# Attention probabilities regrouped by high/low part with both heads interleaved, retimed softmax and evacuation order, paired V tiles per PSUM bank, earlier pool-weight load

A Trainium2 kernel in Tile, reviewed for correctness before it was run.

## The reference

~~~python
import math
import jax, jax.numpy as jnp
from jax import lax
import numpy as np
D_MODEL = 1024
BATCH = 1
SEQ = 1024
DEPTH = 1
CHUNK = 64
D_MIX = D_MODEL
POOL_W = D_MIX // 2
POOL_WINDOWS = (2, 4, 8, 16)
N_POOL = len(POOL_WINDOWS)
POOL_GROUP = POOL_W // N_POOL
ATT_W = D_MIX - POOL_W
N_HEADS = 8
HEAD_DIM = ATT_W // N_HEADS
LEFT_CHUNKS = 8
BAND = (LEFT_CHUNKS + 1) * CHUNK
MAX_REL = 128
N_REL = 2 * MAX_REL + 1
D_FF = 2816
CONV_K = 3
PLE_DIM = 256
IN_COLS = POOL_W + 3 * ATT_W
EPS = 1e-6
kernel_name = "hybrid_pool_chunkattn_convffn_ple"
def rmsnorm(x, g):
    xf = x.astype(jnp.float32)
    y = xf * lax.rsqrt(jnp.mean(xf * xf, axis=-1, keepdims=True) + EPS)
    return (y * g.astype(jnp.float32)).astype(x.dtype)
def pool_mixer(u, w, b, scale):
    B, S, _ = u.shape
    ug = u.reshape(B, S, N_POOL, POOL_GROUP).astype(jnp.float32)
    cs = jnp.cumsum(ug, axis=1)
    cs = jnp.concatenate([jnp.zeros_like(cs[:, :1]), cs], axis=1)
    t = jnp.arange(S)
    pooled = []
    for gi, win in enumerate(POOL_WINDOWS):
        start = jnp.maximum(t + 1 - win, 0)
        cnt = (t + 1 - start).astype(jnp.float32)
        s = cs[:, t + 1, gi] - cs[:, start, gi]
        pooled.append(s / cnt[None, :, None])
    y = (jnp.stack(pooled, axis=2) - ug).astype(u.dtype)
    y = jnp.einsum('bsgc,gcd->bsgd', y, w) + b.reshape(N_POOL, POOL_GROUP)
    return y.reshape(B, S, POOL_W) * scale
def _rel_index():
    i = np.arange(CHUNK)[:, None]
    j = np.arange(BAND)[None, :]
    dist = i + LEFT_CHUNKS * CHUNK - j
    return (np.clip(dist, -MAX_REL, MAX_REL) + MAX_REL).astype(np.int32)
def chunk_attention(q, k, v, rel_bias):
    B, S, H, Dh = q.shape
    nc = S // CHUNK
    pad = LEFT_CHUNKS * CHUNK
    kp = jnp.pad(k, ((0, 0), (pad, 0), (0, 0), (0, 0)))
    vp = jnp.pad(v, ((0, 0), (pad, 0), (0, 0), (0, 0)))
    bias = rel_bias.astype(jnp.float32)[:, _rel_index()]
    qc = q.reshape(B, nc, CHUNK, H, Dh).transpose(1, 0, 2, 3, 4)
    scale = 1.0 / math.sqrt(Dh)
    band_pos = jnp.arange(BAND)
    def one_chunk(args):
        c, qb = args
        kb = lax.dynamic_slice_in_dim(kp, c * CHUNK, BAND, axis=1)
        vb = lax.dynamic_slice_in_dim(vp, c * CHUNK, BAND, axis=1)
        s = jnp.einsum('bqhd,bkhd->bhqk', qb, kb).astype(jnp.float32) * scale + bias
        valid = band_pos + c * CHUNK >= pad
        s = jnp.where(valid[None, None, None, :], s, -jnp.inf)
        pr = jax.nn.softmax(s, axis=-1).astype(vb.dtype)
        return jnp.einsum('bhqk,bkhd->bqhd', pr, vb)
    out = lax.map(one_chunk, (jnp.arange(nc), qc))
    return out.transpose(1, 0, 2, 3, 4).reshape(B, S, H * Dh)
def causal_dwconv(h, w, b):
    S = h.shape[1]
    hp = jnp.pad(h, ((0, 0), (CONV_K - 1, 0), (0, 0)))
    y = hp[:, 0:S] * w[0]
    for kk in range(1, CONV_K):
        y = y + hp[:, kk:kk + S] * w[kk]
    return y + b
def setup_inputs(seed: int = 0) -> dict:
    key = jax.random.key(seed)
    ks = jax.random.split(key, 20)
    f32 = jnp.float32
    nrm = lambda k, shape, s: (jax.random.normal(k, shape, f32) * s).astype(f32)
    return {
        "x": nrm(ks[0], (BATCH, SEQ, D_MODEL), 1.0),
        "p": nrm(ks[1], (DEPTH, BATCH, SEQ, PLE_DIM), 1.0),
        "norm_mix_g": 1.0 + nrm(ks[2], (DEPTH, D_MODEL), 0.02),
        "w_in": nrm(ks[3], (DEPTH, D_MODEL, IN_COLS), D_MODEL ** -0.5),
        "pool_w": nrm(ks[4], (DEPTH, N_POOL, POOL_GROUP, POOL_GROUP), POOL_GROUP ** -0.5),
        "pool_b": nrm(ks[5], (DEPTH, POOL_W), 0.01),
        "pool_scale": 1.0 + nrm(ks[6], (DEPTH, POOL_W), 0.1),
        "rel_bias": nrm(ks[7], (DEPTH, N_HEADS, N_REL), 0.5),
        "w_out": nrm(ks[8], (DEPTH, D_MIX, D_MODEL), 0.5 * D_MIX ** -0.5),
        "norm_ffn_g": 1.0 + nrm(ks[9], (DEPTH, D_MODEL), 0.02),
        "w_up": nrm(ks[10], (DEPTH, D_MODEL, 2 * D_FF), D_MODEL ** -0.5),
        "conv_w": nrm(ks[11], (DEPTH, CONV_K, D_FF), CONV_K ** -0.5),
        "conv_b": nrm(ks[12], (DEPTH, D_FF), 0.01),
        "w_down": nrm(ks[13], (DEPTH, D_FF, D_MODEL), 0.5 * D_FF ** -0.5),
        "norm_ple_g": 1.0 + nrm(ks[14], (DEPTH, D_MODEL), 0.02),
        "w_ple_gate": nrm(ks[15], (DEPTH, D_MODEL, D_MODEL), D_MODEL ** -0.5),
        "b_ple_gate": nrm(ks[16], (DEPTH, D_MODEL), 0.01),
        "w_ple": nrm(ks[17], (DEPTH, PLE_DIM, D_MODEL), 0.5 * PLE_DIM ** -0.5),
        "final_g": 1.0 + nrm(ks[18], (D_MODEL,), 0.02),
    }
def reference(x, p, norm_mix_g, w_in, pool_w, pool_b, pool_scale, rel_bias, w_out,
              norm_ffn_g, w_up, conv_w, conv_b, w_down, norm_ple_g, w_ple_gate,
              b_ple_gate, w_ple, final_g):
    B, S, _ = x.shape
    h = x
    for i in range(DEPTH):
        hn = rmsnorm(h, norm_mix_g[i])
        z = hn @ w_in[i]
        u = z[..., :POOL_W]
        q, k, v = jnp.split(z[..., POOL_W:], 3, axis=-1)
        q = q.reshape(B, S, N_HEADS, HEAD_DIM)
        k = k.reshape(B, S, N_HEADS, HEAD_DIM)
        v = v.reshape(B, S, N_HEADS, HEAD_DIM)
        a = pool_mixer(u, pool_w[i], pool_b[i], pool_scale[i])
        o = chunk_attention(q, k, v, rel_bias[i])
        h = h + jnp.concatenate([a, o], axis=-1) @ w_out[i]
        hn = rmsnorm(h, norm_ffn_g[i])
        up = hn @ w_up[i]
        gt, val = up[..., :D_FF], up[..., D_FF:]
        gt = causal_dwconv(gt, conv_w[i], conv_b[i])
        h = h + (jax.nn.gelu(gt, approximate=False) * val) @ w_down[i]
        hn = rmsnorm(h, norm_ple_g[i])
        gate = jax.nn.sigmoid(hn @ w_ple_gate[i] + b_ple_gate[i])
        h = h + gate * (p[i] @ w_ple[i])
    return rmsnorm(h, final_g)
_drawn_inputs = setup_inputs
def setup_inputs(seed=0):
    import zlib
    import numpy as np
    out = dict(_drawn_inputs(seed))
    spreads = {}
    factors = {'norm_mix_g': 8.0,
     'pool_b': 42.288,
     'rel_bias': 3.711,
     'norm_ffn_g': 6.795,
     'conv_b': 39.396,
     'norm_ple_g': 64.0,
     'b_ple_gate': 64.0,
     'final_g': 8.423,
     'p': 2.801,
     'w_ple_gate': 4.211,
     'w_ple': 2.81}
    for name, (base, spread) in spreads.items():
        noise = np.random.default_rng([zlib.crc32(name.encode()), seed]).standard_normal(out[name].shape)
        drawn = base * np.exp(spread * noise) if base else spread * noise
        out[name] = __import__('jax').numpy.asarray(drawn.astype(out[name].dtype))
    for name, factor in factors.items():
        out[name] = (out[name] * factor).astype(out[name].dtype)
    return out
~~~

## The kernel before

This version passed the check below.

Parts that the change does not touch are left out, as marked.

~~~python
import numpy as np
import concourse.bass as bass
import concourse.tile as tile
from concourse import mybir
F32 = mybir.dt.float32
F32R = mybir.dt.float32r
AF = mybir.ActivationFunctionType
ALU = mybir.AluOpType
P = 128
SEQ = 1024
D = 1024
KT = D // P
NTOK = SEQ // P
N_HEADS = 8
HD = 64
BANDT = 5
FF = 2816
NF = FF // P
PLE = 256
MAX_REL = 128
WINDOWS = (2, 4, 8, 16)
HIST = 16
EPS = 1e-6
BIG = 3.0e38
C_GMIX = 0
C_CW = C_GMIX + KT
C_CB = C_CW + 3 * NF
C_PB = C_CB + NF
C_PS = C_PB + 4
C_GF = C_PS + 4
C_GP = C_GF + KT
C_BG = C_GP + KT
C_GL = C_BG + KT
NVEC = C_GL + KT
FORMS = {
# ... lines 36 to 43 left out
DOWN_W = {1: ((0, 0),), 2: ((0, 1),), 5: ((1, 0), (1, 1)), 4: ((1, 1),), 6: ((0, 0),), 7: ((1, 0), (0, 0)), 3: ((0, 1),)}
DOWN_A = {1: ((0, 0),), 2: ((1, 0),), 5: ((0, 0), (0, 1)), 4: ((1, 0), (0, 0), (0, 1), (1, 1)), 6: ((1, 1),),
          7: ((0, 1), (1, 1)), 3: ((1, 1),)}
DOWN_ORDER = (1, 2, 5, 4, 6, 7, 3)
GROWING_W, GROWING_A, NEGATIVE = (5, 6, 3), (5, 6), (2, 4, 7)
OUT_ORDER = (4, 5, 6, 7, 0, 1, 2, 3)
ROOM = (5.5, 5.5, 6, 5.5, 7, 5.5, 7)
STEP = 0.68
LATER = 8
DRAIN = 9
WARM = 8
AHEAD = 60
UNITS = [(c, ts) for c in range(N_HEADS // 2) for ts in [(0, 1)] + [(t,) for t in range(2, NTOK)]]
NU = len(UNITS)
PER = NU // (N_HEADS // 2)
def key_tiles(u):
    return sum(min(t + 1, BANDT) for t in UNITS[u][1]) if 0 <= u < NU else 0
def trunk(tc, xT, pT, vecs, w_qk0, w_in, w_v, bias, counts, pool_w, w_out, w_up, w_down,
          w_gate, w_ple, out):
    nc = tc.nc
    act, dve, pe, pool, sp = nc.scalar, nc.vector, nc.tensor, nc.gpsimd, nc.sync
    with tc.tile_pool(name="sb", bufs=1) as sb, \
            tc.tile_pool(name="ps", bufs=1, space=bass.MemoryType.PSUM) as pp, \
            tc.manual_schedule(engines={mybir.EngineType.PE}):
        vec = sb.tile([P, NVEC], F32, name="vec")
        small = sb.tile([P, 88], F32, name="small")
        R = sb.tile([P, 32768], F32R, name="R")
        F = sb.tile([P, 15488], F32, name="F")
        ident = sb.tile([P, P], F32, name="ident")
        PS = pp.tile([P, 8, 512], F32, name="PS")
        b_pool = tc.tile_pool(name="b1", bufs=1)
        B = b_pool.__enter__().tile([P, 8192], F32R, name="B")
        KW = 256
# ... lines 77 to 80 left out
        def f(kb, n):
            return F[:, int(kb * KW):int(kb * KW) + n]
        def rv(ap):
            return ap.bitcast(F32)
        def mm3(ps, ahi, alo, bhi, blo, first, last, more=False):
            pe.matmul(ps, ahi, bhi, start=first, stop=False, skip_group_check=more)
            pe.matmul(ps, ahi, blo, start=False, stop=False, skip_group_check=more)
            pe.matmul(ps, alo, bhi, start=False, stop=last, skip_group_check=more)
        def split(src, hi, lo, pinned=False):
            both = (act.activation(hi, src, AF.Copy),
                    dve.tensor_tensor(lo, src, rv(hi), ALU.subtract))
            if pinned:
                for i in both:
                    tc.keep_in_program_order(i)
        mhalf = small[:, 0:1]
        pool.memset(mhalf, -0.5)
        pool.memset(ident, 0.0)
        pool.affine_select(out=ident, in_=ident, compare_op=ALU.not_equal, fill=1.0, base=0,
                           pattern=[[-1, P]], channel_multiplier=1)
        act.activation(small[:, 1:2], mhalf, AF.Exp)
        rstd_tok = small[:, 8:16]
        st = [small[:, b:b + 3] for b in (24, 27, 30, 33, 56, 59, 62, 66)]
        cnt = small[:, 40:56]
        xh = [r(32 * h, 8192) for h in range(2)]
        XTH = [a[:, 0:4096].rearrange("p (k t) -> p k t", k=KT) for a in xh]
        XTL = [a[:, 4096:8192].rearrange("p (k t) -> p k t", k=KT) for a in xh]
        V = r(64, 8192).rearrange("p (k h c) -> p k h c", k=NTOK, h=N_HEADS)
        Q = [r(96 + 4 * x, 1024) for x in range(2)]
        K = [[r(104 + 8 * s + 4 * x, 1024) for x in range(2)] for s in range(2)]
        wring = [(r(120 + 8 * s, 1024).rearrange("p (k c) -> p k c", k=KT),
                  r(124 + 8 * s, 1024).rearrange("p (k c) -> p k c", k=KT)) for s in range(2)]
        PT = [r(136 + 12 * s, 3072).rearrange("p (x k q) -> p x k q", x=2, k=6) for s in range(2)]
        raw = [f(4 * s, 1024) for s in range(2)]
        rstd_bc = f(8, 1024)
        biasb = [f(b, 640) for b in (12, 14.5, 57.5)]
        Sb = [f(b, 640) for b in (17, 19.5)]
        o32 = f(22, 4096).rearrange("p (h t) -> p h t", h=4)
        qk32 = [f(38 + 4 * s, 1024) for s in range(2)]
        U = f(38, 4 * (HIST + SEQ)).rearrange("p (g t) -> p g t", g=4)
        T1 = f(54.25, 272)
        T2 = f(55.3125, 272)
        temps = [[f(57.5, 272), f(58.5625, 272)], [T1, T2]]
        otmp = f(56.375, 256)
        xraw = [f(22 + 4 * k, 1024) for k in range(KT)]
# ... lines 125 to 128 left out
        rawn = [0, 0]
        def load(src, n=1024):
            t = raw[rawn[0] % 2][:, 0:n]
            rawn[0] += 1
            sp.dma_start(t, src)
            return t
        w0h = r(112, 2048).rearrange("p (k c) -> p k c", k=KT)
        w0l = r(120, 2048).rearrange("p (k c) -> p k c", k=KT)
        wv1 = [r(b, 2048).rearrange("p (k c) -> p k c", k=KT) for b in (128, 136)]
        wv2 = [[r(120 + 8 * z + 4 * x, 1024).rearrange("p (k c) -> p k c", k=4) for x in range(2)] for z in range(2)]
        VT0 = 3
        def v_mm(t, k, ps, wv):
            ts_ = slice((t % 4) * P, (t % 4 + 1) * P)
            mm3(ps, XTH[t // 4][:, k, ts_], XTL[t // 4][:, k, ts_], wv[0][:, k], wv[1][:, k],
                k == 0, k == KT - 1)
        def v_ps(t):
            return PS[:, (4, 5, 6, 4, 5, 6, 7, 3)[t], 0:256]
        def start_mm(k):
            for h in range(2):
                for c in range(2):
                    mm3(PS[:, 2 * c + h], w0h[:, k, c * P:(c + 1) * P], w0l[:, k, c * P:(c + 1) * P],
                        XTH[h][:, k], XTL[h][:, k], k == 0, k == KT - 1)
        def start_v(k):
            for t in range(VT0):
                v_mm(t, k, v_ps(t), wv1)
        wq = f(0, 2048).rearrange("p (k c) -> p k c", k=KT)
        warm = r(152, 512)
        dve.memset(rv(warm), 0.0)
        for _ in range(WARM):
            pe.matmul(PS[:, 7], warm[:, 0:P], warm, start=True, stop=True)
        blocks = {(0, 0): (0, 1), (0, 1): (1, 2), (1, 1): (2, 4), (3, 1): (4, 8)}
        def squared(k):
# ... lines 161 to 163 left out
        for k in range(KT):
            xs = xraw[k]
            for h in range(2):
                sp.dma_start(xs[:, h * 512:(h + 1) * 512], xT[k, :, h * 512:(h + 1) * 512])
                if k == 0 and h == 0:
                    act.dma_start(vec, vecs)
                if k % 2 and h:
                    sp.dma_start(wvraw[k // 2], w_v[0, :, (k - 1) * 256:(k + 1) * 256])
                if (k, h) in blocks:
                    ka, ke = blocks[k, h]
                    sp.dma_start(wq[:, ka:ke], w_qk0[:, ka * 256:ke * 256].rearrange("p (k c) -> p k c", c=256))
            g = vec[:, C_GMIX + k:C_GMIX + k + 1]
            for h in range(2):
                xk = xs[:, h * 512:(h + 1) * 512]
                act.activation(XTH[h][:, k], xk, AF.Copy, scale=g)
                dve.scalar_tensor_tensor(XTL[h][:, k], xk, g, rv(XTH[h][:, k]), ALU.mult, ALU.subtract)
                if h == 0:
                    split(wq[:, k], w0h[:, k], w0l[:, k])
            if k % 2:
                wv = wvraw[k // 2].rearrange("p (k c) -> p k c", k=2)
                split(wv, wv1[0][:, k - 1:k + 1], wv1[1][:, k - 1:k + 1])
            if k:
                squared(k - 1)
# ... lines 187 to 190 left out
        squared(KT - 1)
        sp.dma_start(cnt, counts)
        for t in range(NTOK):
            pe.matmul(PS[:, 7, t:t + 1], xraw[0][:, t * P:(t + 1) * P], ones, start=True, stop=True)
        dve.tensor_scalar(rstd_tok, PS[:, 7, 0:NTOK], 1.0 / D, EPS, ALU.mult, ALU.add)
        pool.tensor_tensor(rstd_tok, rstd_tok, mhalf.to_broadcast([P, NTOK]), ALU.pow)
        start_mm(KT - 1)
        start_v(KT - 1)
        def v_outs(t, half, ps):
            s = rstd_tok[:, t:t + 1]
            pv = ps.rearrange("p (h c) -> p h c", h=4)
            hs = slice(4 * half, 4 * half + 4)
            hi, lo = V[:, t, hs, 0:HD], V[:, t, hs, HD:2 * HD]
            return (lambda: act.activation(hi, pv, AF.Copy, scale=s),
                    lambda: dve.scalar_tensor_tensor(lo, pv, s, rv(hi), ALU.mult, ALU.subtract))
        def v_out(t, half, ps):
            for fn in v_outs(t, half, ps):
                fn()
        def qk_out(c, h, ps):
            hs = slice(h * 512, (h + 1) * 512)
            dve.tensor_tensor(qk32[c][:, hs], ps, rstd_bc[:, hs], ALU.mult)
        laid = set()
        pending, now, owed = [], [0.0], set()
        def push(t, *fns):
            for n, fn in enumerate(fns):
                pending.append((t + 0.8 * n, len(pending), fn))
        def flush():
            todo = sorted(pending, key=lambda p: p[:2])
            pending.clear()
            owed.clear()
            for _, _, fn in todo:
                fn()
        def lay(c, x, h):
            z = slice(h * 512, (h + 1) * 512)
            def last(fn):
# ... lines 226 to 228 left out
            if x:
                hi, lo = [a[:, z] for a in K[c % 2]]
                return [lambda: act.activation(hi, src, AF.Copy),
                        lambda: last(lambda: dve.tensor_tensor(lo, src, rv(hi), ALU.subtract))]
            hi, lo = [a[:, z] for a in Q]
            return [lambda: act.activation(hi, src, AF.Copy, scale=-0.125),
                    lambda: last(lambda: dve.scalar_tensor_tensor(lo, src, -0.125, rv(hi), ALU.mult, ALU.subtract))]
        later, tail = [], []
        def run_later(n):
# ... lines 238 to 240 left out
        def rstd_rows(h):
            for t in range(4):
                pe.transpose(PS[:, 7, t * P:(t + 1) * P], rstd_tok[:, 4 * h + t:4 * h + t + 1].to_broadcast([P, P]),
                             ident)
            act.activation(rstd_bc[:, h * 512:(h + 1) * 512], PS[:, 7], AF.Copy)
            for c in range(2):
                qk_out(c, h, PS[:, 2 * c + h])
        def v_tile(t):
            for k in range(KT):
                v_mm(t, k, v_ps(t), wv1)
        for t in range(VT0):
            v_out(t, 0, v_ps(t))
        for t in range(VT0, NTOK):
            if t < VT0 + 2:
                rstd_rows(t - VT0)
            v_tile(t)
            v_out(t, 0, v_ps(t))
        for h in range(2):
            for x in range(2):
                later += lay(0, x, h)
        run_later(len(later))
        for s in range(2):
            dve.memset(rv(PT[s][:, :, 0, P:2 * P]), 0.0)
            dve.memset(rv(PT[s][:, :, 5, 0:P]), 0.0)
        def load_bias(h):
            b = biasb[h % 3]
            sp.dma_start(b, bias[h])
            def turned():
                act.activation(b, b, AF.Copy, scale=-1.0)
                pool.memset(b[0:64, 576:640], BIG)
                pool.memset(b[64:128, 0:64], BIG)
            return turned
        def softmax(todo):
            for i, (x, b, ps, S, s_) in enumerate(todo):
                z = 2 * i / len(todo)
                def least(b=b, ps=ps, S=S, s_=s_):
                    if len(ps.shape) == 3:
                        dve.tensor_tensor_reduce(
                            S.rearrange("p (a b) -> p a b", a=2), ps,
                            b.rearrange("p (a b) -> p a b", a=2), 1.0, BIG, ALU.add, ALU.min, s_[:, 0:1])
                    else:
                        dve.tensor_tensor_reduce(S, ps, b, 1.0, BIG, ALU.add, ALU.min, s_[:, 0:1])
                def scaled(x=x, S=S, s_=s_):
                    if x:
                        act.activation(S, S, AF.Copy, scale=s_[:, 2:3])
                    else:
                        dve.tensor_scalar(S, S, s_[:, 2:3], None, ALU.mult)
                push(1.0 + 0.8 * z, least)
                push(1.9 + 0.85 * z, lambda S=S, s_=s_: act.activation(
                    S, S, AF.Exp, bias=s_[:, 0:1], scale=-1.0, accum_out=s_[:, 1:2]))
                push(3.4 + 0.35 * z, lambda s_=s_: dve.reciprocal(s_[:, 2:3], s_[:, 1:2]))
                push(3.9 + 0.1 * z, scaled)
        halves = [slice(HD * x, HD * x + HD) for x in range(2)]
        def scores(u):
            c, ts = UNITS[u]
            Kh, Kl = K[c % 2]
            todo = []
            for z, t in enumerate(ts):
                ki, nk = max(0, t - 4) * P, min(t + 1, BANDT)
                n = nk * P
                wide = n // 2 if nk > 3 else max(n, 256)
                places = [[4 + x + 2 * (z + y) for y in range(2 if nk > 3 else 1)] for x in range(2)]
                for i, (q, k) in enumerate(((Q[0], Kh), (Q[0], Kl), (Q[1], Kh))):
                    for y in range(len(places[0])):
                        for x in range(2):
                            pe.matmul(PS[:, places[x][y], 0:wide], q[halves[x], t * P:(t + 1) * P],
                                      k[halves[x], ki + y * wide:ki + (y + 1) * wide], start=i == 0, stop=i == 2,
                                      tile_position=(HD * x, 0))
                for x in range(2):
                    p0 = places[x][0]
                    ps = PS[:, p0:p0 + 3:2, 0:wide] if nk > 3 else PS[:, p0, 0:n]
                    todo.append((x, biasb[(2 * c + x) % 3][:, 640 - n:640], ps, Sb[x][:, z * P:z * P + n],
                                 st[(4 * u + 2 * z + x) % 8]))
            return todo
        def probs_t(u):
            c, ts = UNITS[u]
            total = key_tiles(u)
            def place(x, m):
                n = total * x + m
                return (2, HD * n) if n < 8 else (6, 384 + HD * (n - 8))
            todo = []
            for x in range(2):
                for m in range(total):
                    bank, col = place(x, m)
                    for y in range(2):
                        pe.transpose(PS[:, bank + y, col:col + HD], Sb[x][halves[y], m * P:(m + 1) * P],
                                     ident[halves[y], halves[y]], tile_position=(HD * y, 0))
                m = 0
                for t in ts:
                    nk = min(t + 1, BANDT)
                    i0 = max(0, t - 4) - (t // 2 * 2 - 4)
                    edge = min(nk, max(0, 8 - total * x - m))
                    parts = [p for p in ((0, edge), (edge, nk)) if p[1] > p[0]]
                    for a, b in parts:
                        bank, col = place(x, m + a)
                        todo.append((x, t % 2 * P, i0 + a, i0 + b, bank, PS[:, bank:bank + 2, col:col + HD * (b - a)]))
                    m += nk
            return todo
        def probs_out(todo):
            n = 0
            for x, q, a, b, bank, ps in todo:
                src = ps.rearrange("p a (k q) -> p a k q", q=HD)
                hi, lo = [PT[x][:, y, a:b, q:q + P].rearrange("p k (a q) -> p a k q", a=2) for y in range(2)]
                push(0.9 if bank > 3 else 0.3 * n, lambda hi=hi, src=src: act.activation(hi, src, AF.Copy))
                push(2.6 + 0.3 * n, lambda lo=lo, src=src, hi=hi: dve.tensor_tensor(lo, src, rv(hi), ALU.subtract))
                n += bank < 4
        credit, turns = 0.0, []
        def values(u):
            nonlocal credit
            c_, ts = UNITS[u]
            w = ts[-1] // 2
            if ts[-1] % 2 == 0:
                return
            while c_ >= 2 and len(v_ready) < 2 * w + 2 or u < NU - 1 and at[0] < 1.6:
                next(fill)
                credit -= 1
                now[0] += STEP
            flush()
            ks = list(range(max(0, 2 * w - 4), 2 * w + 2))
            bank = (bankn[0] + 1) % 2 if u < NU - 1 else 5
            Os = [PS[:, bank, 256 * j:256 * j + 256] for j in range(2)]
            for j in range(2):
                pt = PT[j]
                O = Os[j]
                for n_, k in enumerate(ks):
                    idx = k - (2 * w - 4)
                    pe.matmul(O, V[:, k, 2 * c_ + j], pt[:, 0, idx], start=n_ == 0, stop=False)
                    pe.matmul(O, V[:, k, 2 * c_ + j], pt[:, 1, idx], start=False, stop=n_ == len(ks) - 1)
            for j in range(2):
                act.activation(otmp[halves[j]], Os[j][halves[1 - j]], AF.Copy)
            for j in range(2):
                a = halves[j]
                dve.tensor_tensor(o32[a, c_, w * 256:(w + 1) * 256], Os[j][a], otmp[a], ALU.add)
        nw = [0]
        bankn = [0]
        at = [0]
        blocks_, ready = [8 + 1, 4 + 1, 8 + 2, 4 + 2, None, 8 + 3, 4 + 3, 2, 3, 0, 1], {}
        wvr, there = [], set()
        def split_later(ct, parts, soon=False):
            t = now[0] if soon else max(5.2, now[0] + 0.4)
            for i, (src, hi, lo) in enumerate(parts):
                def low(src=src, hi=hi, lo=lo, end=i == len(parts) - 1):
                    dve.tensor_tensor(lo, src, rv(hi), ALU.subtract)
                    if end:
                        there.add(ct)
                push(t + 0.7 * i, lambda src=src, hi=hi: act.activation(hi, src, AF.Copy), low)
        def v_weights(z):
            split_later(("v", z), [(wvr[z][:, k], wv2[z][0][:, k], wv2[z][1][:, k])
                                   for k in (slice(0, 2), slice(2, 4))], z == 1)
        def weights(ct):
            if ct in ready:
                return
            if ct is None:
                wvr.extend(load(w_v[1, :, z * 1024:(z + 1) * 1024]).rearrange("p (k c) -> p k c", k=4) for z in range(2))
                v_weights(0)
                return
            hi, lo = ready[ct] = wring[nw[0] % 2]
            nw[0] += 1
            t = load(w_in[ct]).rearrange("p (k c) -> p k c", k=KT)
            split_later(ct, [(t[:, ks], hi[:, ks], lo[:, ks]) for ks in (slice(0, 4), slice(4, 8))], ct == 8 + 3)
        def project(ct, evac, wait=None):
            weights(ct)
            if ct not in there:
                flush()
            hi, lo = ready[ct]
            behind = blocks_[blocks_.index(ct) + 1] if ct != blocks_[-1] else None
            for h in range(2):
# ... lines 408 to 411 left out
                for k in range(KT):
                    mm3(PS[:, bank], hi[:, k], lo[:, k], XTH[h][:, k], XTL[h][:, k], k == 0, k == KT - 1)
                    if (h, k) == (0, 2):
                        weights(behind)
                    at[0] = 0.68 * (k + 1)
                    yield True
                if wait:
                    while not all((wait[0], x, h) in laid for x in wait[1]):
                        yield False
                evac(h, PS[:, bank])
                owed.add(bank)
        def project_v():
            v_weights(1)
            flush()
            for t in range(NTOK):
                bankn[0] += 1
                bank = bankn[0] % 2
                if bank in owed:
                    flush()
                for k in range(KT):
                    if (t, k) == (NTOK - 1, 4):
                        weights(8 + 3)
                    mm3(PS[:, bank, 0:256], XTH[t // 4][:, k, t % 4 * P:(t % 4 + 1) * P],
                        XTL[t // 4][:, k, t % 4 * P:(t % 4 + 1) * P], wv2[k // 4][0][:, k % 4], wv2[k // 4][1][:, k % 4],
                        k == 0, k == KT - 1)
                    if k % 2:
                        at[0] = 0.36 * (k + 1)
                        yield True
                push(now[0] + 0.2, *v_outs(t, 1, PS[:, bank, 0:256]))
                owed.add(bank)
                v_ready.append(t)
        def project_qk(p):
            for x in (1, 0):
                def evac(h, ps, x=x):
                    push(now[0] + 0.2, lambda: qk_out(x, h, ps))
                    qk_ready.append((p, x, h))
                yield from project(4 + 4 * x + p, evac, (p - 1, (x,)))
        def project_u(g):
            def evac(h, ps):
                hs = slice(h * 512, (h + 1) * 512)
                push(now[0] + 0.2, lambda: dve.tensor_tensor(U[:, g, HIST + h * 512:HIST + (h + 1) * 512], ps,
                                                             rstd_bc[:, hs], ALU.mult))
            pool.memset(U[:, g, 0:HIST], 0.0)
            yield from project(g, evac, (N_HEADS // 2 - 1, (0, 1)) if g < 2 else None)
            win = WINDOWS[g]
            eng = pool if g >= 2 else dve
            queue = later if g >= 2 else tail
            Ta, Tb = temps[g // 2]
            for q in (3, 2, 1, 0):
                n = HIST + 256
                u = U[:, g, q * 256:q * 256 + n]
                src, dst, m, lo_ = u, Ta, 1, 0
                while m < win:
                    lo_ += m
                    queue.append(lambda d=dst[:, lo_:n], x=src[:, lo_:n], y=src[:, lo_ - m:n - m]:
                                 eng.tensor_tensor(d, x, y, ALU.add))
                    src, dst = dst, (Tb if dst is Ta else Ta)
                    m *= 2
                queue.append(lambda q=q, u=u, src=src: pool_out(g, q, u, src, eng))
        def pool_out(g, q, u, src, eng):
            win, n, f0 = WINDOWS[g], HIST + 256, HIST
            if q == 0:
                f0 = HIST + win
                eng.tensor_tensor(src[:, HIST:f0], src[:, HIST:f0], cnt[:, 0:win], ALU.mult)
                eng.tensor_tensor(u[:, HIST:f0], src[:, HIST:f0], u[:, HIST:f0], ALU.subtract)
            if g >= 2:
                eng.tensor_tensor(src[:, f0:n], src[:, f0:n], cnt[:, win - 1:win].to_broadcast([P, n - f0]), ALU.mult)
                eng.tensor_tensor(u[:, f0:n], src[:, f0:n], u[:, f0:n], ALU.subtract)
            else:
                eng.scalar_tensor_tensor(u[:, f0:n], src[:, f0:n], 1.0 / win, u[:, f0:n], ALU.mult, ALU.subtract)
        def mix(g):
            if g == 2:
                t = load(pool_w, 512)
                split(t, pwh, pwl)
            yh, yl = ya[g % 2]
            a32 = a32s[g % 2]
            split(U[:, g, HIST:], yh, yl)
            for h in range(2):
                hs = slice(h * 512, (h + 1) * 512)
                ps = PS[:, 6 + h]
                gs = slice(g * P, (g + 1) * P)
                mm3(ps, pwh[:, gs], pwl[:, gs], yh[:, hs], yl[:, hs], True, True)
                act.activation(a32[:, hs], ps, AF.Identity, bias=pbs[:, g:g + 1],
                               scale=vec[:, C_PS + g:C_PS + g + 1])
                split(a32[:, hs], catp[h][:, g, 0], catp[h][:, g, 1])
        def out_weights(n, cs):
            for c in cs:
                t = rawo[rawn[1] % 4]
                rawn[1] += 1
                sp.dma_start(t, w_out[n, c])
                split(t.rearrange("p (d m) -> p d m", d=4), wo[n][:, :, c, 0], wo[n][:, :, c, 1])
        def out_mm(d, h, bank, cs, first, last):
            for i, c in enumerate(cs):
                cat = cato[h] if c >= 4 else catp[h]
                w_ = wo[d // 4][:, d % 4, c]
                mm3(PS[:, bank], w_[:, 0], w_[:, 1], cat[:, c % 4, 0], cat[:, c % 4, 1],
                    first and i == 0, last and i == len(cs) - 1)
        catp = [r(16 * h, 4096).rearrange("p (c x t) -> p c x t", c=4, x=2) for h in range(2)]
        cato = [r(64 + 16 * h, 4096).rearrange("p (c x t) -> p c x t", c=4, x=2) for h in range(2)]
        ya = [(r(144 + 8 * s, 1024), r(148 + 8 * s, 1024)) for s in range(2)]
        pwh, pwl = r(128, 512), r(130, 512)
        a32s = [f(8, 1024), f(12, 1024)]
        pbs = small[:, 72:76]
        dve.tensor_tensor(pbs, vec[:, C_PB:C_PB + 4], vec[:, C_PS:C_PS + 4], ALU.mult)
        wo = [r(b, 8192).rearrange("p (d c x m) -> p d c x m", d=4, c=8, x=2) for b in (32, 96)]
        def rest():
            yield from project_qk(1)
            yield from project_qk(2)
            yield from project_v()
            yield from project_qk(3)
            yield from project_u(2)
            yield from project_u(3)
            yield from project_u(0)
            yield from project_u(1)
        qk_ready, v_ready = [], []
        fill = rest()
        def lay_due(u):
            for c, x, h in list(qk_ready):
                if u >= (c - 1) * PER + (0 if x else PER - 1 if h else 2):
                    qk_ready.remove((c, x, h))
                    push(max(5.2, now[0] + 0.4), *lay(c, x, h))
        for h in range(3):
            load_bias(h)()
        def unit(u):
            nonlocal credit
            now[0] = 0.0
            if u < NU:
                c, ts = UNITS[u]
                for h in range(2 if ts[-1] > 3 else 1):
                    while not all((c, x, h) in laid for x in range(2)):
                        next(fill)
                        lay_due(u - 1)
                        flush()
            if u:
                probs_out(probs_t(u - 1))
            if u < NU:
                softmax(scores(u))
                if u % PER == PER - 1:
                    for h in (2 * c + 3, 2 * c + 4):
                        if h < N_HEADS:
                            push(3.0, lambda h=h: turns.append(load_bias(h)))
                lay_due(u)
                credit += ROOM[u % PER]
                now[0] = 1.25
                while credit >= 1:
                    now[0] += STEP
                    credit -= 1
                    if next(fill, True) is False:
                        break
                    lay_due(u)
            else:
                for _ in range(DRAIN):
                    now[0] += STEP
                    next(fill)
            flush()
            if u:
                values(u - 1)
            if turns and (u % PER == PER - 1 or u % PER == 1):
                turns.pop(0)()
            run_later(LATER)
        weights(8 + 1)
        flush()
        with tc.manual_schedule(engines={mybir.EngineType.Activation, mybir.EngineType.DVE}):
            for u in range(NU + 1):
                unit(u)
        for _ in fill:
            flush()
        flush()
        run_later(len(later))
        for fn in tail:
            fn()
        for h in range(2):
            hs = slice(h * 512, (h + 1) * 512)
            for c in range(4):
                with tc.high_priority(AHEAD):
                    split(o32[:, c, hs], cato[h][:, c, 0], cato[h][:, c, 1])
        HS = [slice(0, 512), slice(512, 1024)]
        H = [f(8 + 4 * d, 1024) for d in range(KT)]
        tmp = [f(b, 512) for b in (48, 52.25, 50, 54.25)]
        Gb = f(48, 2 + SEQ)
        Yb = f(52.25, 1024)
        stat = [small[:, b:b + 4] for b in (24, 28, 32, 36, 56, 60)]
        nst = [0]
        class Norm:
            def __init__(self, ts, acc, sq, ssq_bank, out_bank, whole=True):
                self.whole = whole
                self.ts, self.acc, self.sq, self.n = ts, acc, sq, 0
# ... lines 599 to 601 left out
                self.out = PS[:, out_bank, 0:self.nt * P]
                self.s = stat[z % len(stat)][:, 0:self.nt]
                nst[0] += 1
            def add(self, d, eng=dve):
                src = H[d][:, self.ts]
                self.q = self.sq[self.n % len(self.sq)]
                if self.n == 0:
                    act.activation(self.acc, src, AF.Square)
# ... lines 610 to 614 left out
            def sums(self):
                for t in range(self.nt):
                    ts_ = slice(t * P, (t + 1) * P)
                    pe.matmul(self.ssq[:, t:t + 1], self.acc[:, ts_], ones, start=True, stop=self.whole)
                    if not self.whole:
                        pe.matmul(self.ssq[:, t:t + 1], self.q[:, ts_], ones, start=False, stop=True)
                dve.tensor_scalar(self.s, self.ssq, 1.0 / D, EPS, ALU.mult, ALU.add)
                pool.tensor_tensor(self.s, self.s, mhalf.to_broadcast([P, self.nt]), ALU.pow)
            def rows(self, dst=None):
                for t in range(self.nt):
                    pe.transpose(self.out[:, t * P:(t + 1) * P], self.s[:, t:t + 1].to_broadcast([P, P]), ident)
                if dst is not None:
                    act.activation(dst, self.out, AF.Copy)
        attn, pooled = range(4, 8), range(4)
        first_d = (4, 5, 6, 7, 0, 1, 2, 3)
        out_weights(1, attn)
        out_weights(0, attn)
        first_b = (2, 3, 4, 5, 0, 1, 6, 7)
        for z, d in enumerate(first_d):
            out_mm(d, 0, first_b[z], attn, True, False)
            if 1 <= z <= 4:
                mix((2, 3, 0, 1)[z - 1])
        for d in first_d:
            sp.dma_start(H[d], xT[d])
        out_weights(1, pooled)
        out_weights(0, pooled)
        tc.keep_in_program_order(act.activation(small[:, 2:3], mhalf, AF.Gelu))
        norm_a = Norm(HS[0], tmp[0], tmp[2:3], 6, 6)
        norm_b = Norm(HS[1], tmp[1], tmp[3:4], 6, 6, False)
        for z, d in enumerate(first_d):
            out_mm(d, 0, first_b[z], pooled, False, True)
            dve.tensor_tensor(H[d][:, HS[0]], H[d][:, HS[0]], PS[:, first_b[z]], ALU.add)
            norm_a.add(d)
        b_pool.__exit__(None, None, None)
        v_pool = tc.tile_pool(name="v", bufs=1)
        V = v_pool.__enter__().tile([P, SEQ], F32, name="V")
        t_pool = tc.tile_pool(name="b2", bufs=1)
        TB = t_pool.__enter__().tile([P, 7168], F32, name="TB")
# ... lines 653 to 657 left out
        def put(n, j, src):
            split(src, *forms[n][j])
        wu = [r(32 + 4 * s, 1024).rearrange("p (x k c) -> p x k c", x=2, k=4) for s in range(3)]
        rawu = [f(2 * s, 512) for s in range(4)] + [f(40, 512), f(42, 512)]
# ... lines 662 to 839 left out
        d_pool = tc.tile_pool(name="yd", bufs=1, space=bass.MemoryType.DRAM)
        dp = d_pool.__enter__()
        Yd = {fi: dp.tile([P, SEQ], F32, name=f"Yd{fi}") for fi in range(NF - 2)}
# ... lines 843 to 876 left out
        def group_of(g):
            return range(4 * g, 4 * g + 4)
        def parts(side, g, n):
            if (side, g, n) == ("a", 4, 4):
                return DOWN_A[4][::3], False
# ... lines 882 to 924 left out
        nsplit, ndown = [0], [0]
        def split_next(pinned=False):
            if nsplit[0] == len(sequence) or nsplit[0] > ndown[0]:
                return
# ... lines 929 to 965 left out
        def negative(fi):
            return 1 if fi % 4 < 2 else 0
        def downs(fi, at):
            return {n: [down_next] for i, n in enumerate(steps[fi]) if i in at}
        for fi in range(4):
            up(fi, negative(fi))
            if fi == 0:
                b_pool = tc.tile_pool(name="bq", bufs=1)
                bp = b_pool.__enter__()
                B = bp.tile([P, 3072], F32R, name="BQ")
                RW = bp.tile([P, 4096], F32, name="RW")
# ... lines 977 to 1027 left out
        b_pool = tc.tile_pool(name="po", bufs=1)
        PO = b_pool.__enter__().tile([P, 7168], F32, name="PO")
# ... lines 1030 to 1036 left out
        ng = [0]
        def gate_weights(ks):
            for k in ks:
                t = rawg[ng[0] % 3]
# ... lines 1041 to 1099 left out
        HH = f(8, 8192).rearrange("p (d t) -> p d t", d=KT)
# ... lines 1101 to 1124 left out
        def add_both(d):
# ... lines 1126 to 1128 left out
            last[1].n = last[2].n = d + 1
        def scaled():
            last[1].rows()
            emit(last[1])
# ... lines 1133 to 1180 left out
def _layout(i):
# ... lines 1182 to 1201 left out
    d["counts"] = np.tile((1.0 / np.arange(1, 17)).astype(np.float32)[None, :], (P, 1))
# ... lines 1203 to 1209 left out
def kernel(**inputs):
# ... lines 1211 to 1215 left out
    for name, a in data.items():
        arrays[f"in_{name}"] = a
        args.append(nc.dram_tensor(f"in_{name}", a.shape, mybir.dt.from_np(a.dtype), kind="ExternalInput").ap())
    out = nc.dram_tensor("out_h", (D * SEQ,), F32, kind="ExternalOutput").ap()
# ... lines 1220 to 1225 left out
~~~

## The change

The change stores the transposed probabilities as one high and one low buffer holding both heads side by side, so that one Copy and one subtract evacuate both heads. It retimes the deferred ACT and DVE work of each unit according to whether a values step follows, and moves most of the weight-split subtractions to GpSimd. V projection now packs two token tiles into one PSUM bank, and the pool weights are loaded into a free bias buffer before the mixing stage.

~~~diff
--- before.py
+++ after.py
@@ -108,9 +108,9 @@
         Q = [r(96 + 4 * x, 1024) for x in range(2)]
         K = [[r(104 + 8 * s + 4 * x, 1024) for x in range(2)] for s in range(2)]
         wring = [(r(120 + 8 * s, 1024).rearrange("p (k c) -> p k c", k=KT),
                   r(124 + 8 * s, 1024).rearrange("p (k c) -> p k c", k=KT)) for s in range(2)]
-        PT = [r(136 + 12 * s, 3072).rearrange("p (x k q) -> p x k q", x=2, k=6) for s in range(2)]
+        PT = [r(136 + 12 * y, 3072).rearrange("p (k x q) -> p k x q", x=2, k=6) for y in range(2)]
         raw = [f(4 * s, 1024) for s in range(2)]
         rstd_bc = f(8, 1024)
         biasb = [f(b, 640) for b in (12, 14.5, 57.5)]
         Sb = [f(b, 640) for b in (17, 19.5)]
@@ -259,19 +259,19 @@
             for x in range(2):
                 later += lay(0, x, h)
         run_later(len(later))
         for s in range(2):
-            dve.memset(rv(PT[s][:, :, 0, P:2 * P]), 0.0)
-            dve.memset(rv(PT[s][:, :, 5, 0:P]), 0.0)
+            dve.memset(rv(PT[s][:, 0, :, P:2 * P]), 0.0)
+            dve.memset(rv(PT[s][:, 5, :, 0:P]), 0.0)
         def load_bias(h):
             b = biasb[h % 3]
             sp.dma_start(b, bias[h])
             def turned():
                 act.activation(b, b, AF.Copy, scale=-1.0)
                 pool.memset(b[0:64, 576:640], BIG)
                 pool.memset(b[64:128, 0:64], BIG)
             return turned
-        def softmax(todo):
+        def softmax(todo, valued):
             for i, (x, b, ps, S, s_) in enumerate(todo):
                 z = 2 * i / len(todo)
                 def least(b=b, ps=ps, S=S, s_=s_):
                     if len(ps.shape) == 3:
@@ -287,10 +287,10 @@
                         dve.tensor_scalar(S, S, s_[:, 2:3], None, ALU.mult)
                 push(1.0 + 0.8 * z, least)
                 push(1.9 + 0.85 * z, lambda S=S, s_=s_: act.activation(
                     S, S, AF.Exp, bias=s_[:, 0:1], scale=-1.0, accum_out=s_[:, 1:2]))
-                push(3.4 + 0.35 * z, lambda s_=s_: dve.reciprocal(s_[:, 2:3], s_[:, 1:2]))
-                push(3.9 + 0.1 * z, scaled)
+                push(2.95 + 0.01 * z if valued else 2.95 + 0.55 * z, lambda s_=s_: dve.reciprocal(s_[:, 2:3], s_[:, 1:2]))
+                push(3.9 + 0.1 * z if x else 3.0 + 0.01 * z, scaled)
         halves = [slice(HD * x, HD * x + HD) for x in range(2)]
         def scores(u):
             c, ts = UNITS[u]
             Kh, Kl = K[c % 2]
@@ -315,36 +315,34 @@
         def probs_t(u):
             c, ts = UNITS[u]
             total = key_tiles(u)
             def place(x, m):
-                n = total * x + m
+                n = 2 * m + x
                 return (2, HD * n) if n < 8 else (6, 384 + HD * (n - 8))
-            todo = []
             for x in range(2):
                 for m in range(total):
                     bank, col = place(x, m)
                     for y in range(2):
                         pe.transpose(PS[:, bank + y, col:col + HD], Sb[x][halves[y], m * P:(m + 1) * P],
                                      ident[halves[y], halves[y]], tile_position=(HD * y, 0))
-                m = 0
-                for t in ts:
-                    nk = min(t + 1, BANDT)
-                    i0 = max(0, t - 4) - (t // 2 * 2 - 4)
-                    edge = min(nk, max(0, 8 - total * x - m))
-                    parts = [p for p in ((0, edge), (edge, nk)) if p[1] > p[0]]
-                    for a, b in parts:
-                        bank, col = place(x, m + a)
-                        todo.append((x, t % 2 * P, i0 + a, i0 + b, bank, PS[:, bank:bank + 2, col:col + HD * (b - a)]))
-                    m += nk
+            todo, m = [], 0
+            for t in ts:
+                nk = min(t + 1, BANDT)
+                i0 = max(0, t - 4) - (t // 2 * 2 - 4)
+                for a, b in ((0, min(nk, 4)), (4, nk)):
+                    if b > a:
+                        bank, col = place(0, m + a)
+                        todo.append((t % 2 * P, i0 + a, i0 + b, bank, PS[:, bank:bank + 2, col:col + 2 * HD * (b - a)]))
+                m += nk
             return todo
-        def probs_out(todo):
-            n = 0
-            for x, q, a, b, bank, ps in todo:
-                src = ps.rearrange("p a (k q) -> p a k q", q=HD)
-                hi, lo = [PT[x][:, y, a:b, q:q + P].rearrange("p k (a q) -> p a k q", a=2) for y in range(2)]
-                push(0.9 if bank > 3 else 0.3 * n, lambda hi=hi, src=src: act.activation(hi, src, AF.Copy))
-                push(2.6 + 0.3 * n, lambda lo=lo, src=src, hi=hi: dve.tensor_tensor(lo, src, rv(hi), ALU.subtract))
-                n += bank < 4
+        def probs_out(todo, valued):
+            for q, a, b, bank, ps in todo:
+                src = ps.rearrange("p a (n q) -> p n a q", q=HD)
+                hi, lo = [pt[:, a:b, :, q:q + P].rearrange("p k x (a q) -> p (k x) a q", a=2) for pt in PT]
+                far = bank > 3
+                push(3.6 if far else 0.0, lambda hi=hi, src=src: act.activation(hi, src, AF.Copy))
+                push((3.55 if valued else 4.4) if far else 2.5 if valued else 3.7,
+                     lambda lo=lo, src=src, hi=hi: dve.tensor_tensor(lo, src, rv(hi), ALU.subtract))
         credit, turns = 0.0, []
         def values(u):
             nonlocal credit
             c_, ts = UNITS[u]
@@ -359,14 +357,13 @@
             ks = list(range(max(0, 2 * w - 4), 2 * w + 2))
             bank = (bankn[0] + 1) % 2 if u < NU - 1 else 5
             Os = [PS[:, bank, 256 * j:256 * j + 256] for j in range(2)]
             for j in range(2):
-                pt = PT[j]
                 O = Os[j]
                 for n_, k in enumerate(ks):
                     idx = k - (2 * w - 4)
-                    pe.matmul(O, V[:, k, 2 * c_ + j], pt[:, 0, idx], start=n_ == 0, stop=False)
-                    pe.matmul(O, V[:, k, 2 * c_ + j], pt[:, 1, idx], start=False, stop=n_ == len(ks) - 1)
+                    pe.matmul(O, V[:, k, 2 * c_ + j], PT[0][:, idx, j], start=n_ == 0, stop=False)
+                    pe.matmul(O, V[:, k, 2 * c_ + j], PT[1][:, idx, j], start=False, stop=n_ == len(ks) - 1)
             for j in range(2):
                 act.activation(otmp[halves[j]], Os[j][halves[1 - j]], AF.Copy)
             for j in range(2):
                 a = halves[j]
@@ -376,15 +373,16 @@
         at = [0]
         blocks_, ready = [8 + 1, 4 + 1, 8 + 2, 4 + 2, None, 8 + 3, 4 + 3, 2, 3, 0, 1], {}
         wvr, there = [], set()
         def split_later(ct, parts, soon=False):
-            t = now[0] if soon else max(5.2, now[0] + 0.4)
+            t = now[0] - 0.3 if soon else max(5.2, now[0] + 0.4)
             for i, (src, hi, lo) in enumerate(parts):
                 def low(src=src, hi=hi, lo=lo, end=i == len(parts) - 1):
-                    dve.tensor_tensor(lo, src, rv(hi), ALU.subtract)
+                    (dve if soon else pool).tensor_tensor(lo, src, rv(hi), ALU.subtract)
                     if end:
                         there.add(ct)
-                push(t + 0.7 * i, lambda src=src, hi=hi: act.activation(hi, src, AF.Copy), low)
+                push(t + 0.7 * i * (not soon), lambda src=src, hi=hi: act.activation(hi, src, AF.Copy))
+                push(t + (0.25 + 0.02 * i if soon else 0.8 + 0.7 * i), low)
         def v_weights(z):
             split_later(("v", z), [(wvr[z][:, k], wv2[z][0][:, k], wv2[z][1][:, k])
                                    for k in (slice(0, 2), slice(2, 4))], z == 1)
         def weights(ct):
@@ -422,35 +420,44 @@
                 owed.add(bank)
         def project_v():
             v_weights(1)
             flush()
-            for t in range(NTOK):
+            for t0 in range(0, NTOK, 2):
                 bankn[0] += 1
                 bank = bankn[0] % 2
                 if bank in owed:
                     flush()
-                for k in range(KT):
-                    if (t, k) == (NTOK - 1, 4):
+                order = [(t, z) for t in (t0, t0 + 1) for z in range(2)]
+                if t0 in (0, NTOK - 2):
+                    order[1:3] = order[2:0:-1]
+                for i, (t, z) in enumerate(order):
+                    ps = PS[:, bank, 256 * (t % 2):256 * (t % 2) + 256]
+                    if (t0, i) == (NTOK - 2, 2):
                         weights(8 + 3)
-                    mm3(PS[:, bank, 0:256], XTH[t // 4][:, k, t % 4 * P:(t % 4 + 1) * P],
-                        XTL[t // 4][:, k, t % 4 * P:(t % 4 + 1) * P], wv2[k // 4][0][:, k % 4], wv2[k // 4][1][:, k % 4],
-                        k == 0, k == KT - 1)
-                    if k % 2:
-                        at[0] = 0.36 * (k + 1)
-                        yield True
-                push(now[0] + 0.2, *v_outs(t, 1, PS[:, bank, 0:256]))
+                    for k in range(4 * z, 4 * z + 4):
+                        mm3(ps, XTH[t // 4][:, k, t % 4 * P:(t % 4 + 1) * P],
+                            XTL[t // 4][:, k, t % 4 * P:(t % 4 + 1) * P], wv2[z][0][:, k % 4], wv2[z][1][:, k % 4],
+                            i == 0 and k == 0, k == KT - 1, True)
+                        if k % 2:
+                            at[0] = 1.44 * i + 0.36 * (k % 4 + 1)
+                            yield True
+                for z in range(2):
+                    t = t0 + z
+                    hi, lo = v_outs(t, 1, PS[:, bank, 256 * z:256 * z + 256])
+                    push(now[0], hi)
+                    push(now[0] + 0.5, lo)
+                    v_ready.append(t)
                 owed.add(bank)
-                v_ready.append(t)
         def project_qk(p):
             for x in (1, 0):
                 def evac(h, ps, x=x):
-                    push(now[0] + 0.2, lambda: qk_out(x, h, ps))
+                    push(max(now[0], 3.6), lambda: qk_out(x, h, ps))
                     qk_ready.append((p, x, h))
                 yield from project(4 + 4 * x + p, evac, (p - 1, (x,)))
         def project_u(g):
             def evac(h, ps):
                 hs = slice(h * 512, (h + 1) * 512)
-                push(now[0] + 0.2, lambda: dve.tensor_tensor(U[:, g, HIST + h * 512:HIST + (h + 1) * 512], ps,
+                push(max(now[0], 3.6), lambda: dve.tensor_tensor(U[:, g, HIST + h * 512:HIST + (h + 1) * 512], ps,
                                                              rstd_bc[:, hs], ALU.mult))
             pool.memset(U[:, g, 0:HIST], 0.0)
             yield from project(g, evac, (N_HEADS // 2 - 1, (0, 1)) if g < 2 else None)
             win = WINDOWS[g]
@@ -479,11 +486,8 @@
                 eng.tensor_tensor(u[:, f0:n], src[:, f0:n], u[:, f0:n], ALU.subtract)
             else:
                 eng.scalar_tensor_tensor(u[:, f0:n], src[:, f0:n], 1.0 / win, u[:, f0:n], ALU.mult, ALU.subtract)
         def mix(g):
-            if g == 2:
-                t = load(pool_w, 512)
-                split(t, pwh, pwl)
             yh, yl = ya[g % 2]
             a32 = a32s[g % 2]
             split(U[:, g, HIST:], yh, yl)
             for h in range(2):
@@ -528,9 +532,9 @@
         def lay_due(u):
             for c, x, h in list(qk_ready):
                 if u >= (c - 1) * PER + (0 if x else PER - 1 if h else 2):
                     qk_ready.remove((c, x, h))
-                    push(max(5.2, now[0] + 0.4), *lay(c, x, h))
+                    push(max(4.8, now[0] + 0.4), *lay(c, x, h))
         for h in range(3):
             load_bias(h)()
         def unit(u):
             nonlocal credit
@@ -541,12 +545,13 @@
                     while not all((c, x, h) in laid for x in range(2)):
                         next(fill)
                         lay_due(u - 1)
                         flush()
+            valued = u > 0 and UNITS[u - 1][1][-1] % 2 == 1
             if u:
-                probs_out(probs_t(u - 1))
+                probs_out(probs_t(u - 1), valued)
             if u < NU:
-                softmax(scores(u))
+                softmax(scores(u), valued)
                 if u % PER == PER - 1:
                     for h in (2 * c + 3, 2 * c + 4):
                         if h < N_HEADS:
                             push(3.0, lambda h=h: turns.append(load_bias(h)))
@@ -570,14 +575,18 @@
                 turns.pop(0)()
             run_later(LATER)
         weights(8 + 1)
         flush()
+        pw = f(57.5, 512)
         with tc.manual_schedule(engines={mybir.EngineType.Activation, mybir.EngineType.DVE}):
             for u in range(NU + 1):
                 unit(u)
+                if u == NU - PER + 2:
+                    sp.dma_start(pw, pool_w)
         for _ in fill:
             flush()
         flush()
+        split(pw, pwh, pwl)
         run_later(len(later))
         for fn in tail:
             fn()
         for h in range(2):
~~~

## The check

The check is the build for the chip, then a run in the instruction-level simulator with its race detector on. The run must end, and the outputs must be finite and agree with the reference within bounds. The ways it can end:

A. it passes
B. a data race: two accesses to the same memory (SBUF, PSUM or DRAM) that nothing orders, a PSUM bank conflict among them
C. a semaphore race: a wait that different increments can meet, or an increment or clear that is not ordered with a wait and can change what the wait sees
D. deadlock or hang: instructions wait on each other for ever, whether the build finds the cycle, the simulator stops, or the run times out
E. NaN or inf turns up in an output or on the way
F. wrong values: finite, but they differ from the reference by more than the check allows
G. a read of memory that was never written or still holds another tile's data, or an access out of bounds
H. the build refuses the kernel: no space, an operand or instruction that the hardware rules do not allow, or a check of the builder such as low-precision accumulation
I. the chip stops the program with an error

## The review, before the run

**How order is decided.** `flush` runs closures by `sorted(pending, key=lambda p: p[:2])`, and the dependency tracker sees accesses in that traced order. A consumer with a smaller time than its producer is therefore a legal read of old data. No semaphore repairs it, so every new time constant needs checking for all trip shapes.

**Softmax, four-entry units (least trust).** For `ts == (0, 1)`, `todo` has four entries, with z = 0, 0.5, 1, 1.5 and x = 0, 1, 0, 1. At u = 0, `valued` is False.
- Entry 2 (x = 0, z = 1): the Exp is at 1.9 + 0.85 = 2.75 and the reciprocal at 2.95 + 0.55 = 3.5.
- `scaled` for the same entry is at `3.0 + 0.01 * z` = 3.01, so the multiply is traced before the reciprocal it needs.
- Its `s_` is `st[(0 + 2 + 0) % 8]` = `small[:, 30:33]`, so the multiply reads column 32. Nothing shown writes that column before u = 0.
- Unwritten memory is NaN in the simulator. `dve.tensor_scalar(S, S, s_[:, 2:3], None, ALU.mult)` therefore makes `Sb[0][:, 128:384]` NaN. This passes through the transposes and `PT` into head 0 of tokens 128–255, then through `w_out` to the output.
- The old times were 3.4 + 0.35z and 3.9 + 0.1z, which kept the order.

At u = 7, 14 and 21, `valued` is True. Entry 3 (z = 1.5) has its Exp at 3.175 but its reciprocal at 2.965. The reciprocal reads the sum before Exp writes it. At u = 7 the slot is `st[7]`, never used earlier, so this is NaN again. At u = 14 it is a stale finite sum.

Two-entry units are in order: Exp 1.9 and 2.75, reciprocals from 2.95, scaling from 3.0.

**Probability evacuation.** For a far part (bank 6), hi is at 3.6, but lo is at 3.55 when `valued`. With t = 5 or 7, lo subtracts the previous contents of `PT[0]`, so hi + lo becomes 2·new − old. This is finite but wrong. Near parts are safe (hi 0.0, lo 2.5 or 3.7), and so is the far part when not valued (3.6, then 4.4).

**PT layout: safe.** Each half is 6·2·256 = 3072 columns. `(k x)` merges with step 256, and the source `p n a q` has the same shape. `place` gives n = 2m + x: m < 4 stays in banks 2–3, and m = 4 takes columns 384–511 of banks 6–7. The scores use at most columns 0–319 there. The memsets cover the same idle blocks, and the values matmuls index `PT[0][:, idx, j]` consistently.

**Paired V tiles: safe.** Only `i == 0 and k == 0` starts the bank. The second tile finds its written-bits clear and overwrites, which is the disjoint-column idiom in the Trainium skill's PSUM page. Yields stay at 32. For t0 = 6 the reorder finishes both z = 0 halves before `weights(8 + 3)` reuses ring 0, which aliases `wv2[0]`.

**Split on GpSimd: safe.** Operands are all in SBUF, and each low follows its high (0.8 against 0, or 0.25 against 0).

**QK evacuation and lay: safe.** `qk_out` is at `max(now, 3.6)` and lay at `max(4.8, now + 0.4)`.

**Pool weights: safe.** `pw` shares `biasb[2]`, whose last head is 5. The load at u = 23 falls among heads 6 and 7. The split precedes the `tail` use of `temps[0]`, and the write to `pwh` is tracked against the weight ring.

**Races and deadlock.** The misplaced reads are traced accesses, so they get ordinary write-after-read ordering. They are wrong data rather than races. Program order on ACT and DVE creates no cycle.

The u = 0 misorder comes first, and it produces NaN rather than a merely wrong number.

A 3%, B 3%, C 1%, D 3%, E 56%, F 19%, G 12%, H 2%, I 1%.

Forecast: E.

## The result

The version read memory that it had not written, or went out of bounds.

~~~text
RuntimeError: Attempt to read data for sbuf tensor small_64 (id: 7) accessed memory that's uninitialized
~~~

## The repair

A later version passed the same check. Against the failing version:

~~~diff
--- before.py
+++ after.py
@@ -282,20 +282,20 @@
                         dve.tensor_tensor_reduce(S, ps, b, 1.0, BIG, ALU.add, ALU.min, s_[:, 0:1])
                 def scaled(x=x, S=S, s_=s_):
                     if x:
                         act.activation(S, S, AF.Copy, scale=s_[:, 2:3])
                     else:
                         dve.tensor_scalar(S, S, s_[:, 2:3], None, ALU.mult)
                 push(1.0 + 0.8 * z, least)
                 push(1.9 + 0.85 * z, lambda S=S, s_=s_: act.activation(
                     S, S, AF.Exp, bias=s_[:, 0:1], scale=-1.0, accum_out=s_[:, 1:2]))
-                push(2.95 + 0.01 * z if valued else 2.95 + 0.55 * z, lambda s_=s_: dve.reciprocal(s_[:, 2:3], s_[:, 1:2]))
-                push(3.9 + 0.1 * z if x else 3.0 + 0.01 * z, scaled)
+                push(max(2.95 + 0.01 * z, 1.91 + 0.85 * z) if valued else 2.95 + 0.55 * z, lambda s_=s_: dve.reciprocal(s_[:, 2:3], s_[:, 1:2]))
+                push(3.9 + 0.1 * z if x else 3.0 + (0.01 if valued else 0.55) * z, scaled)
         halves = [slice(HD * x, HD * x + HD) for x in range(2)]
         def scores(u):
             c, ts = UNITS[u]
             Kh, Kl = K[c % 2]
             todo = []
             for z, t in enumerate(ts):
                 ki, nk = max(0, t - 4) * P, min(t + 1, BANDT)
                 n = nk * P
                 wide = n // 2 if nk > 3 else max(n, 256)
@@ -333,19 +333,19 @@
                         bank, col = place(0, m + a)
                         todo.append((t % 2 * P, i0 + a, i0 + b, bank, PS[:, bank:bank + 2, col:col + 2 * HD * (b - a)]))
                 m += nk
             return todo
         def probs_out(todo, valued):
             for q, a, b, bank, ps in todo:
                 src = ps.rearrange("p a (n q) -> p n a q", q=HD)
                 hi, lo = [pt[:, a:b, :, q:q + P].rearrange("p k x (a q) -> p (k x) a q", a=2) for pt in PT]
                 far = bank > 3
-                push(3.6 if far else 0.0, lambda hi=hi, src=src: act.activation(hi, src, AF.Copy))
+                push(3.5 if far else 0.0, lambda hi=hi, src=src: act.activation(hi, src, AF.Copy))
                 push((3.55 if valued else 4.4) if far else 2.5 if valued else 3.7,
                      lambda lo=lo, src=src, hi=hi: dve.tensor_tensor(lo, src, rv(hi), ALU.subtract))
         credit, turns = 0.0, []
         def values(u):
             nonlocal credit
             c_, ts = UNITS[u]
             w = ts[-1] // 2
             if ts[-1] % 2 == 0:
                 return
@@ -371,19 +371,19 @@
         nw = [0]
         bankn = [0]
         at = [0]
         blocks_, ready = [8 + 1, 4 + 1, 8 + 2, 4 + 2, None, 8 + 3, 4 + 3, 2, 3, 0, 1], {}
         wvr, there = [], set()
         def split_later(ct, parts, soon=False):
             t = now[0] - 0.3 if soon else max(5.2, now[0] + 0.4)
             for i, (src, hi, lo) in enumerate(parts):
                 def low(src=src, hi=hi, lo=lo, end=i == len(parts) - 1):
-                    (dve if soon else pool).tensor_tensor(lo, src, rv(hi), ALU.subtract)
+                    (dve if soon or ct == 8 + 1 else pool).tensor_tensor(lo, src, rv(hi), ALU.subtract)
                     if end:
                         there.add(ct)
                 push(t + 0.7 * i * (not soon), lambda src=src, hi=hi: act.activation(hi, src, AF.Copy))
                 push(t + (0.25 + 0.02 * i if soon else 0.8 + 0.7 * i), low)
         def v_weights(z):
             split_later(("v", z), [(wvr[z][:, k], wv2[z][0][:, k], wv2[z][1][:, k])
                                    for k in (slice(0, 2), slice(2, 4))], z == 1)
         def weights(ct):
             if ct in ready:
~~~

## Which parts matter

Each of these was run through the same check:

- only the part of the repair at lines 291 to 292 (from `push(2.95 + 0.01 * z if valued else 2.95 + 0.55 * z, lambda s_=s_: dve`) of the failing version: gave wrong values ("output 0 (1, 1024, 1024): relative error 2.380e-01 (under 2e-2 is asked for); farthest at (0, 965, 647): -16.100566864013672 for 6.831366539001465")
- only the part of the repair at lines 342 to 342 (from `push(3.6 if far else 0.0, lambda hi=hi, src=src: act.activation(hi, sr`) of the failing version: read memory that it had not written, or went out of bounds, as before
- only the part of the repair at lines 380 to 380 (from `(dve if soon else pool).tensor_tensor(lo, src, rv(hi), ALU.subtract)`) of the failing version: read memory that it had not written, or went out of bounds, as before
- the repair without its part at lines 291 to 292 (from `push(2.95 + 0.01 * z if valued else 2.95 + 0.55 * z, lambda s_=s_: dve`) of the failing version: read memory that it had not written, or went out of bounds, as before
- the repair without its part at lines 342 to 342 (from `push(3.6 if far else 0.0, lambda hi=hi, src=src: act.activation(hi, sr`) of the failing version: gave wrong values ("output 0 (1, 1024, 1024): relative error 2.380e-01 (under 2e-2 is asked for); farthest at (0, 965, 647): -16.100566864013672 for 6.831366539001465")
- the repair without its part at lines 380 to 380 (from `(dve if soon else pool).tensor_tensor(lo, src, rv(hi), ALU.subtract)`) of the failing version: passed the check

## Why

**The fault.** Each deferred closure gets a time, and `flush` runs them by `sorted(pending, key=lambda p: p[:2])`. Within one flush the times, with push order for ties, therefore decide whether a producer comes ahead of its consumer in the traced order. ACT and DVE are under `tc.manual_schedule` here, so each of the two engines issues its own work in that order, and between the engines the dependencies follow the traced order. Two changed lines in `softmax` break that order in units with `ts == (0, 1)`:

- `push(2.95 + 0.01 * z if valued else 2.95 + 0.55 * z, ...)` for the reciprocal
- `push(3.9 + 0.1 * z if x else 3.0 + 0.01 * z, scaled)`

Such a unit has four entries, with z = 0, 0.5, 1, 1.5 and x = 0, 1, 0, 1.

**Unit 0, `valued` False.** Entry 2 has x = 0 and z = 1. Its Exp is at 2.75, its reciprocal at 3.5 and its `scaled` at 3.01. The multiply `dve.tensor_scalar(S, S, s_[:, 2:3], None, ALU.mult)` runs before the reciprocal that fills its scale. The slot is `st[2]`, which is `small[:, 30:33]`, so column 32 is read. No line shown has written it by then. The message names the tensor `small_64`, which fits.

**Unit 7, `valued` True.** Entry 3 has z = 1.5, with Exp at 3.175 and reciprocal at 2.965. Its slot is `st[7]`. Single-tile units use only slots 0, 1, 4 and 5, and unit 0 uses 0 to 3. By the lines shown, the sum in column 67 is thus also unwritten when it is read. At units 14 and 21 the same order would read an old sum.

The old times, `3.4 + 0.35 * z` and `3.9 + 0.1 * z`, kept Exp, reciprocal and scaling in order for all four entries.

**What the repair does.** Lines 291 to 292 remove the message:

- When not valued, scaling for x = 0 moves to 3.0 + 0.55z, always 0.05 after the reciprocal.
- When valued, `max(2.95 + 0.01 * z, 1.91 + 0.85 * z)` gives 3.185 at z = 1.5, just after the Exp at 3.175.

This is a cure: the dependency is restored and no dummy write hides it. The repair without these lines still reads unwritten memory.

**A second fault was hidden behind the first.** With only lines 291 to 292 repaired, the run gave wrong values, with a relative error of 2.380e-01. The far Copy was at 3.6 and its valued subtract at 3.55, so the low part subtracted the previous high part. High plus low then made 2·new − old. The old bytes had been written (idx 5, columns 128–255, by tile 1 and later by tile 3), so no unwritten read arose there. Far parts with `valued` occur only for tiles 5 and 7, and the farthest output, token 965, lies in tile 7. Moving the Copy to 3.5 cures this; without it the same error returns.

**Unrelated.** Line 380 changes which engine does one weight split. The repair without it passed.

**Not settled.** The message names no column or instruction. Unit 0 is first by code order, but the runs do not separate it from unit 7. Repairing line 291 or line 292 alone is not run.

## On a chip

Yes, by the code. The chip would follow the same order, scale head 0's probabilities for tokens 128–255 by whatever column 32 held, and use sums not yet computed in later pair units, while the far subtract would still use old data. What unwritten SBUF holds on a chip is not shown, so the size of that error is unknown.

## The review in hindsight

The review named the cause but chose another letter. It worked out entry 2 of unit 0 (reciprocal at 3.5, `scaled` at 3.01, column 32 of `small` unwritten). It also found the late Exp at unit 7 and the far Copy at 3.6 against the subtract at 3.55. The runs bear out that the two softmax lines cause the unwritten read, without separating unit 0 from unit 7. They also bear out the far Copy and the judgement that the split on GpSimd was safe.

The step that went wrong comes after "Unwritten memory is NaN in the simulator." From there it followed a NaN through `Sb`, the transposes and `w_out` to the output, and gave E 56% against G 12%. It assumed that the read itself would be let through. The simulator stopped at the read of `small`, before a value could be computed from it.

The review had already noted that "Nothing shown writes that column before u = 0". That is a read of never-written memory, and it comes earlier than any NaN in its own chain of events. Asking which event comes first would have pointed to G.

## What to carry to other kernels

Where deferred work is sorted by hand-set times, tabulate producer and consumer times for every entry count and every branch of the time expressions, since a shape with more entries can break an order that the common shape keeps. Where semaphores are derived from the traced order, a consumer sorted first is still synchronised and simply reads old data: unwritten on first use of the slot, stale on later use. After the first such fault is found, check the other retimed pairs too, because a stale read can hide behind an unwritten one.
